# A change to a kernel

A Trainium2 kernel in raw Bass. Each change is traced through the code before it is run; then its result is given, and at the end why.

## The inputs

From the reference program:

~~~python
D_MODEL = 1024
BATCH = 1
SEQ = 1024
DEPTH = 1
N_MIXERS = 2
POOL_EXPAND = 2
D_POOL = POOL_EXPAND * D_MODEL
POOL_WINDOWS = (2, 4, 8, 16)
N_POOL_GROUPS = len(POOL_WINDOWS)
POOL_GROUP = D_POOL // N_POOL_GROUPS
HEAD_DIM = 64
N_HEADS = D_MODEL // HEAD_DIM
N_KV = 4
HPG = N_HEADS // N_KV
D_ATT = N_HEADS * HEAD_DIM
D_KV = N_KV * HEAD_DIM
N_BRANCH = 3
CMP_BLOCK = 32
CMP_STRIDE = 16
CMP_HIDDEN = 4 * HEAD_DIM
SEL_BLOCK = 64
SEL_TOPN = 8
WINDOW = 256
Q_BLOCK = 64
NSA_SPLITS = (D_ATT, D_KV, D_KV, D_KV, D_KV, D_KV, D_KV, D_ATT, N_BRANCH * N_HEADS)
NSA_VALUE_SLOTS = (2, 4, 6)
D_NSA_IN = sum(NSA_SPLITS)
N_POOL_LAYERS = (DEPTH + N_MIXERS - 1) // N_MIXERS
N_NSA_LAYERS = DEPTH // N_MIXERS
DN_ALPHA = (2.0 * DEPTH) ** 0.25
DN_BETA = (8.0 * DEPTH) ** -0.25
LN_EPS = 1e-5
NEG_INF = -1e30
FORCE_SCORE = 1e9
DEPTH_2 = 2
GRID_W = 64
CTX_LEN = 256
N_HEADS_2 = D_MODEL // HEAD_DIM
A_KV_HEADS = 4
A_GROUPS = N_HEADS_2 // A_KV_HEADS
A_WINDOW = 128
A_BLOCK = 128
def setup_inputs(seed=0):
    out = dict(first_inputs(seed))
    for name, value in second_inputs(seed + 1).items():
        if name != "x":
            out[name + "_2"] = value
    return out
def setup_inputs(seed=0):
    import zlib
    import numpy as np
    out = dict(_drawn_inputs(seed))
    spreads = {}
    factors = {'ln_b': 2.734,
     'pool_scale': 79.561,
     'b_ada_2': 8.0,
     'a_sink_2': 44.691,
     'b_rel_bias_2': 4.474,
     'ctx_2': 2.864}
    for name, (base, spread) in spreads.items():
        noise = np.random.default_rng([zlib.crc32(name.encode()), seed]).standard_normal(out[name].shape)
        drawn = base * np.exp(spread * noise) if base else spread * noise
        out[name] = __import__('jax').numpy.asarray(drawn.astype(out[name].dtype))
    for name, factor in factors.items():
        out[name] = (out[name] * factor).astype(out[name].dtype)
    return out
~~~

## The kernel

This version passes the check below. Parts that the changes do not touch are left out, as marked.

~~~python
from collections import namedtuple
from contextlib import ExitStack
import numpy as np
import concourse.bass as bass
from concourse import mybir
F32 = mybir.dt.float32
F32R = mybir.dt.float32r
ALU = mybir.AluOpType
ACT = mybir.ActivationFunctionType
P = 128
D = 1024
S = 1024
C = 256
TC = S + C
KT = D // P
HALF = 512
# ... lines 17 to 21 left out
LN_EPS = 1e-5
ALPHA_1 = 2.0 ** 0.25
ALPHA_2 = 4.0 ** 0.25
MASKED = -1e30
NO_MAX = 3e38
SLOTS = 4
GROUPS = 4
WINDOWS = (2, 4, 8, 16)
PAD = 16
W_SLOTS = 3
L1_UNITS = 14
L1_CHUNKS = 8 * 2 + 2 * 4 + 4 * 4
ADA_UNITS = 48
OUT_AGAIN = ((0, 1, 3, 4, 5, 6, 7), (3, 4, 5, 6, 7))
OUT_UNITS = tuple(KT + len(again) for again in OUT_AGAIN)
L1_LAST = (GROUPS - 1) * L1_UNITS
A_UNIT = GROUPS * L1_UNITS + 4
AO_UNIT = A_UNIT + 20
B_UNIT = AO_UNIT + OUT_UNITS[0]
BO_UNIT = B_UNIT + 4 * PAIRS
ALL_UNITS = BO_UNIT + OUT_UNITS[1]
UNIT_SRC = list(range(GROUPS * L1_UNITS)) + list(range(L1_LAST + 10, L1_LAST + 14))
UNIT_SRC += range(GROUPS * L1_UNITS, GROUPS * L1_UNITS + 20 + KT)
A_OUT = UNIT_SRC[-1] + 1 - KT
UNIT_SRC += [A_OUT + o for o in OUT_AGAIN[0]] + list(range(A_OUT + KT, A_OUT + KT + 4 * PAIRS + KT))
UNIT_SRC += [A_OUT + KT + 4 * PAIRS + o for o in OUT_AGAIN[1]]
assert len(UNIT_SRC) == ALL_UNITS
LAT_CHUNKS = [(0, HALF), (HALF, HALF)]
ALL_CHUNKS = LAT_CHUNKS + [(S, C)]
# ... lines 51 to 56 stand in the diff
LN0 = (0, 8, 18)
GRID = 64
ROWS = S // GRID
KEY_COL = (0, 8, 24, 32)
COL_TYPE = (0, 1, 1, 2)
KEY_ROWS, KEY_COLS = 12, 32
LAT_KEYS = KEY_ROWS * KEY_COLS
KEYS = LAT_KEYS + C
KEY_TILES = KEYS // P
TAB_R, TAB_C = 23, 63
TAB_RUN = TAB_R * TAB_C - (7 * TAB_C + 15)
TAB_ROWS = 16
B_BUILDS = 6
LAST_BIAS_USE = ((1, 6), (1, 7), (0, 0), (0, 2), (0, 3), (0, 4))
TILES = (S // P + C // P, S // P)
TILE0 = (0, PAIRS * TILES[0])
STEP0 = tuple(2 * t for t in TILE0)
B_STEPS = 2 * TILES[1]
V_TILE, V_TURNS, V_TILES = (0, 3), (2, 3), (S // P + C // P, 18)
STAGED = PAIRS - 2
A_PLAN = [[("k", 0), ("q", 0), ("v", 0), ("g", 0), ("t", 0)], [("q", 1), ("g", 1)], [("q", 2), ("k", 1), ("g", 2)],
          [("q", 3), ("v", 1), ("g", 3)]] + [[("q", j), ("g", j)] for j in range(4, PAIRS)]
B_PLAN = [[(kind, 0) for kind in "qkvgt"]] + [[(kind, j) for kind in "vqkg"] for j in range(1, PAIRS)]
PLANS = (A_PLAN, B_PLAN)
ROPES = [part for stage in A_PLAN for part in stage if part[0] in "qk"]
A_START = [("k", 2), ("q", 2), ("k", 0), ("v", 2), ("q", 0), ("v", 0), ("k", 1), ("q", 1), ("v", 1)] + [("g", n) for n in range(3)] + [("t", n) for n in range(3)]
B_START = [("q", 0), ("k", 0), ("v", 0), ("k", 2), ("v", 2), ("q", 1), ("k", 1), ("v", 1), ("g", 0), ("g", 1)]
B_START += [("t", n) for n in range(5)]
STARTS = (A_START, B_START)
Chunk = namedtuple("Chunk", "index kind pair n unit t0 tn k0 steps")
def lay_out(layer, unit, index):
    turns = ([(0, 4), (4, 4), (8, 2)], [(0, 4), (4, 4), (8, 4), (12, 4), (16, 2)])[layer]
    stages = []
    for stage in PLANS[layer]:
        row = []
        for kind, pair in stage:
            if kind == "t":
                row += [Chunk(0, kind, pair, n, None, t0, tn, 0, tn) for n, (t0, tn) in enumerate(turns)]
            else:
                spans = LAT_CHUNKS if layer == 1 and kind in "qg" else ALL_CHUNKS
                row += [Chunk(0, kind, pair, n, unit, t0, tn, 0, KT) for n, (t0, tn) in enumerate(spans)]
# ... lines 98 to 104 left out
def out_chunks(layer, unit, index):
# ... lines 106 to 111 left out
    return [Chunk(index + i, kind, o, n, unit + u, *ALL_CHUNKS[n], k0, steps) for i, (kind, o, n, u, k0, steps) in enumerate(row)]
# ... lines 113 to 159 left out
def in_parts(row, parts):
    cost = [(c, k, c.tn * 0.00134 if c.kind != "t" else 0.11) for c in row for k in range(c.steps)]
# ... lines 162 to 195 left out
class Chain:
    def __init__(self, eng, sem):
        self.eng, self.sem, self.base = eng, sem, 0
    def __call__(self, ins):
        ins.then_inc(self.sem, 1)
        self.base += 1
        self.eng.wait_ge(self.sem, self.base)
def build(nc, a):
    ctx = ExitStack()
    sems = {}
    def sem(name):
        sems[name] = ctx.enter_context(nc.semaphore(name))
        return sems[name]
# ... lines 209 to 229 left out
    par = sb("par", [P, 12, KT])
# ... lines 231 to 246 left out
    act_buf = sb("act_buf", [P, KT, TC])
# ... lines 248 to 259 left out
    def gate_tile(n):
        if n < 2:
            return sz01[:, n, :].rearrange("p (a b) -> p a b", b=C)
        return act_buf[:, 4 * (n - 2):4 * (n - 2) + 4, S:TC]
# ... lines 264 to 268 left out
    u_tmp = sb("u_tmp", [P, MOD_SLOTS, HALF], offset=after_u)
# ... lines 270 to 311 left out
    b_vt = sb("b_vt", [P, 18 * P])
    bias = sb("bias", [P, 2, 2, KEYS])
    tab = [sb("tab0", [P, TAB_ROWS * TAB_C], offset=ada_at), sb("tab1", [P, TAB_ROWS * TAB_C])]
    psum = ctx.enter_context(nc.psum_tensor("psum", [P, 8 * HALF], F32))
    def bank(n, count=1):
        return psum[:, n * HALF:(n + count) * HALF]
    pj = [bank(6), bank(7)]
    ps_first = [bank(4), bank(5)]
    ps_score = [bank(0, 2), bank(2, 2)]
    ps_pt = [bank(4), bank(5)]
    ps_out = bank(3)[:, HALF - P:HALF]
    ps_rows = [bank(2 * n, 2) for n in range(ROW_SLOTS)]
    ps_back = bank(4, 2)
    c_silu = [bank(2 * who, 2) for who in range(2)]
    ada_products = bank(4, 2)
    residual = [nc.dram_tensor(f"residual{n}", [KT, P, TC if n == 0 else S], F32, kind="Internal").ap()
                for n in range(2)]
    staged = [nc.dram_tensor(f"staged{n}", [STAGED, P, TC if n == 0 else S], F32, kind="Internal").ap()
              for n in range(2)]
    w_loaded = [sem(f"w_loaded{n}") for n in range(W_SLOTS)]
    w_hi_done, w_split = sem("w_hi_done"), sem("w_split")
    ada_loaded, ada_done = sem("ada_loaded"), sem("ada_done")
    last_done = sem("last_done")
    pj_done, pj_free = sem("pj_done"), [sem("pj_free0"), sem("pj_free1")]
    const_loaded, ctx_loaded = sem("const_loaded"), sem("ctx_loaded")
    x_loaded = [sem(f"x_loaded{k}") for k in range(KT)]
    u_first = sem("u_first")
    x_hi_done, x_split, x_scaled, c_ready = sem("x_hi_done"), sem("x_split"), sem("x_scaled"), sem("c_ready")
    u_used, m_split, g_hi_done, g_split = sem("u_used"), sem("m_split"), sem("g_hi_done"), sem("g_split")
# ... lines 341 to 346 stand in the diff
    early_loaded = sem("early_loaded")
    rope_loaded, mask_loaded, rows_loaded = sem("rope_loaded"), sem("mask_loaded"), sem("rows_loaded")
    rope_turned, rope_scaled = sem("rope_turned"), sem("rope_scaled")
    rope_added, rows_hi = sem("rope_added"), sem("rows_hi")
    q_split, k_split, b_hi_done = sem("q_split"), sem("k_split"), sem("b_hi_done")
    tab_loaded, bias_ready = sem("tab_loaded"), sem("bias_ready")
    score_done, logit_done, prob_done = sem("score_done"), sem("logit_done"), sem("prob_done")
    rec_done, prob_scaled = sem("rec_done"), sem("prob_scaled")
    pt_done, pt_act, pt_dve = sem("pt_done"), sem("pt_act"), sem("pt_dve")
    pv_done, gate_tanh, gated = sem("pv_done"), sem("gate_tanh"), sem("gated")
    y_stored, y_loaded = sem("y_stored"), [sem(f"y_loaded{k}") for k in range(STAGED)]
    y_more, y_late_hi, y_late = [sem(f"y_more{k}") for k in range(STAGED)], sem("y_late_hi"), sem("y_late")
    y_hi_done, y_split, y_split_pool = sem("y_hi_done"), sem("y_split"), sem("y_split_pool")
    out_scaled, out_ready, last_ready = sem("out_scaled"), sem("out_ready"), sem("last_ready")
    out_stored = [sem(f"out_stored{s}") for s in range(OUT_SLOTS)]
    dve_step, pool_step = sem("dve_step"), sem("pool_step")
    block = ctx.enter_context(nc.Block())
    def start_at_one(eng, ready, value, signals):
        for s in signals:
            eng.wait_ge(ready, value).then_inc(s, 1)
    def after(eng, signal, count):
        return eng.wait_ge(signal, count + 1)
    def consumed(eng, c):
        after(eng, pj_free[c.index % 2], c.index // 2 + 1)
    def one(ap):
        return ap.rearrange("a p n -> (a p) n")
    def col(t, n, lo=None, hi=None):
        lo, hi = lo or 0, hi or t.shape[2]
        return t[:, bass.ds(n, 1), lo:hi].rearrange("p a n -> p (a n)")
# ... lines 376 to 406 left out
    def y_spans(layer):
        return ((ALL_CHUNKS[0], ALL_CHUNKS[2], ALL_CHUNKS[1]), LAT_CHUNKS)[layer]
    def mod_count(layer, ch):
        return len(MODS[0]) * layer + KT * (MOD_ORDER[layer].index(ch) + 1)
# ... lines 411 to 415 left out
    def _(sp):
# ... lines 417 to 426 left out
        for k in range(KT):
            if k < W_SLOTS:
                load_unit(k)
            sp.dma_start(act_buf[:, k, 0:S], a["x_t"][:, k, :]).then_inc(x_loaded[k], 16)
        load_ada(0)
        for g in range(GROUPS):
            for u in range(L1_UNITS + (4 if g == GROUPS - 1 else 0)):
# ... lines 434 to 438 left out
                if g == GROUPS - 1 and u == 9:
                    sp.wait_ge(g_split, 8 * GROUPS)
                    sp.dma_start(act_buf[:, :, S:TC], a["ctx_t"]).then_inc(ctx_loaded, 16)
# ... lines 442 to 444 left out
        def store_residual(layer, n):
            t0, tn = ALL_CHUNKS[MOD_ORDER[layer][n]] if layer == 0 else LAT_CHUNKS[n]
            sp.wait_ge(res_ready, KT * (3 * layer + n + 1))
            sp.dma_start(residual[layer][:, :, t0:t0 + tn].rearrange("k p n -> p k n"), act_buf[:, :, t0:t0 + tn]).then_inc(res_stored, 16)
# ... lines 449 to 452 left out
        def load_y(layer, loaded, spans, chunks):
            sp.wait_ge(pj_done, chunks)
            sp.wait_ge(y_stored, 16 * STAGED * (layer + 1))
            for k in range(STAGED):
                for t0, tn in spans:
                    sp.dma_start(y_all[:, k, t0:t0 + tn], staged[layer][k, :, t0:t0 + tn]).then_inc(loaded[k], 16)
# ... lines 459 to 462 left out
        def load_res(layer, i):
            for c in RES[layer][i]:
                sp.dma_start(res[:, i % 2, c.t0:c.t0 + c.tn], residual[layer][c.pair, :, c.t0:c.t0 + c.tn]).then_inc(
# ... lines 466 to 524 left out
            for h in range(2):
                load_tab(sp, j + 1, h)
            load_unit(n + 2)
            if j < STAGED:
                load_unit(n + 3)
                store_y(1, j)
        load_y(1, y_loaded, Y_FIRST[1], BO_CHUNK - 1)
        load_early(1)
        load_unit(BO_UNIT + 2)
        load_y(1, y_more, LAT_CHUNKS[1:], BO_CHUNK)
        load_out(1)
        for i in range(3, S // P - 1):
            store_out(i)
        store_last()
        for s in range(OUT_SLOTS):
            sp.wait_ge(out_stored[s], 16 * (S // P // OUT_SLOTS + (s == OUT_SLOTS - 1)))
        sp.wait_ge(res_stored, 16 * 5)
        sp.wait_ge(y_stored, 16 * 2 * STAGED)
    @block.gpsimd
    def _(pool):
        step = Chain(pool, pool_step)
        def split(n):
            slot = n % W_SLOTS
            pool.wait_ge(w_loaded[slot], 16 * (n // W_SLOTS + 1))
            pool.tensor_copy(w_hi[:, slot, :], w_raw[:, slot, :]).then_inc(w_hi_done, 1)
            pool.wait_ge(w_hi_done, n + 1)
            pool.tensor_tensor(w_lo[:, slot, :], w_raw[:, slot, :], w_hi[:, slot, :].bitcast(F32),
                               ALU.subtract).then_inc(w_split, 1)
        def residuals(layer, ch):
            t0, tn = ALL_CHUNKS[ch]
            for k in range(KT):
                pool.wait_ge(mod_done, mod_count(layer, ch) - KT + k + 1)
                x = act_buf[:, k, t0:t0 + tn]
                if ch == 2:
                    ins = pool.tensor_scalar(x, x, ALPHA_2, None, ALU.mult)
                else:
                    ins = pool.tensor_scalar(x, x, par[:, 4 + 6 * layer, k:k + 1], par[:, 5 + 6 * layer, k:k + 1],
                                             ALU.mult, ALU.add)
                ins.then_inc(res_ready, 1)
        def root(ln, i):
            n = LN0[ln] + i
            s = slice(n % ROW_SLOTS, n % ROW_SLOTS + 1)
            pool.wait_ge(ln_var, n + 1)
            if n >= ROW_SLOTS:
                pool.wait_ge(ln_norm, n - ROW_SLOTS + 1)
            pool.tensor_tensor(rstd[:, s], var_eps[:, s], minus_half[:, :], ALU.pow).then_inc(ln_rstd, 1)
        step(pool.memset(minus_half[:, :], -0.5))
        for n in range(A_UNIT - 2):
            split(n)
        root(0, 0)
        split(A_UNIT - 2)
        root(0, 1)
        root(0, 2)
        split(A_UNIT - 1)
        root(0, 3)
        split(A_UNIT)
        split(A_UNIT + 1)
        root(0, 4)
        root(0, 5)
        split(A_UNIT + 2)
        root(0, 6)
        root(0, 7)
        def rope(kind, pair):
            n, raw = ROPES.index((kind, pair)), a_raw[kind, pair]
            pool.wait_ge(rope_turned, n + 1)
            pool.tensor_tensor(a_swap[:, :], a_swap[:, :], rope_sin[:, :], ALU.mult).then_inc(rope_scaled, 1)
            if pair:
                pool.tensor_tensor(raw[:, 0:S], raw[:, 0:S], rope_cos[:, :], ALU.mult).then_inc(rope_scaled, 1)
        def split_y(layer, *pairs):
            for k in pairs:
# ... lines 595 to 600 left out
                for t0, tn in Y_FIRST[layer]:
                    ins = pool.tensor_copy(u_hi[:, k, t0:t0 + tn], src[:, t0:t0 + tn])
# ... lines 603 to 612 left out
        for ch in MOD_ORDER[0]:
            residuals(0, ch)
# ... lines 615 to 622 left out
        for k in POOL_LOW[0]:
            pool.wait_ge(y_hi_done, k + 1)
            for t0, tn in Y_FIRST[0]:
                ins = pool.tensor_tensor(u_lo[:, k, t0:t0 + tn], y_all[:, k, t0:t0 + tn], u_hi[:, k, t0:t0 + tn].bitcast(F32),
# ... lines 627 to 631 left out
        pool.memset(bias[:, :, :, LAT_KEYS:KEYS], 0.0).then_inc(pool_step, 1)
# ... lines 633 to 644 left out
        def bias_tile(j, b):
# ... lines 646 to 649 left out
            for h in range(2):
# ... lines 651 to 654 left out
                dst = bias[:, h, slot, 0:LAT_KEYS].rearrange("p (r c) -> p r c", c=KEY_COLS)
                cm = col_mask[:, kind, :].rearrange("p (a c) -> p a c", a=1).to_broadcast([P, KEY_ROWS, KEY_COLS])
                rm = row_mask[:, half, :].rearrange("p (r a) -> p r a", a=1).to_broadcast([P, KEY_ROWS, KEY_COLS])
                step(pool.tensor_tensor(dst, src, cm, ALU.add))
                pool.tensor_tensor(dst, dst, rm, ALU.add).then_inc(bias_ready, 1)
# ... lines 660 to 692 left out
        def add_row(t):
            pool.wait_ge(out_scaled, t + 1)
            out = out_tile[:, t % OUT_SLOTS, :]
            pool.tensor_tensor(out, out, b_row[:, :], ALU.add).then_inc(out_ready, 1)
# ... lines 697 to 708 left out
    def _(pe):
# ... lines 710 to 720 left out
        def to_rows(ln, i):
            n, t = LN0[ln] + i, LN_TILES[ln][i]
            if n >= ROW_SLOTS:
                pe.wait_ge(ln_norm, n - ROW_SLOTS + 1)
            turn_tiles(ps_rows[n % ROW_SLOTS], [act_buf[:, k, t * P:(t + 1) * P] for k in range(KT)]).then_inc(ln_turned, 1)
        def to_columns(ln, i):
            n = LN0[ln] + i
            pe.wait_ge(ln_norm, n + 1)
            if n:
                pe.wait_ge(ln_stored, n)
# ... lines 731 to 784 left out
        def work(layer, part):
            for c, lo, hi in part:
# ... lines 787 to 791 left out
                if c.kind == "t":
# ... lines 793 to 796 left out
                    for t in range(c.t0 + lo, c.t0 + hi):
                        mm = pe.transpose(out[:, (t - c.t0) * P:(t - c.t0 + 1) * P], rows[:, t * P:(t + 1) * P], ident[:, :])
                else:
                    slot = c.unit % W_SLOTS
                    for n in range(lo, hi):
                        k = c.k0 + n
                        w = slice(k * P, (k + 1) * P)
                        mm = product(out[:, 0:c.tn], (w_hi[:, slot, w], w_lo[:, slot, w]),
                                     (u_hi[:, k, c.t0:c.t0 + c.tn], u_lo[:, k, c.t0:c.t0 + c.tn]), n == 0, n == c.steps - 1)
# ... lines 806 to 876 left out
        def project(layer, row, n, lo=0, hi=KT):
            c = row[n]
            ch = [t0 for t0, _ in ALL_CHUNKS].index(c.t0)
            if c.t0 in [d.t0 for d in row[:n]]:
                work(layer, [(c, lo, hi)])
                return
            for k in range(lo, hi):
                pe.wait_ge(mod_split, mod_count(layer, ch) - KT + k + 1)
# ... lines 885 to 960 left out
        def last_pair_there(layer, c):
            if c.t0 == HALF:
                pe.wait_ge(y_late, (KT - 1) * (layer + 1))
            pe.wait_ge(y_split, LOW_COUNT[0] * layer + KT - len(POOL_LOW[layer]) + [t0 for t0, _ in y_spans(layer)].index(c.t0))
        def last_step(layer, c):
# ... lines 966 to 968 left out
            product(bank(c.index % 4)[:, 0:c.tn], (w_hi[:, slot, w], w_lo[:, slot, w]),
                    (u_hi[:, c.k0, c.t0:c.t0 + c.tn], u_lo[:, c.k0, c.t0:c.t0 + c.tn]), True, True).then_inc(last_done, 1)
# ... lines 971 to 1010 left out
    def _(act):
# ... lines 1012 to 1021 left out
        for k in range(KT):
            act.wait_ge(x_loaded[k], 16)
            act.activation(x_hi[:, k, :], act_buf[:, k, 0:S], ACT.Copy).then_inc(x_hi_done, 1)
        act.wait_ge(const_loaded, 16 * len(loads))
        for who in range(2):
            act.activation(c_silu[who], c_in[:, who, :], ACT.Silu).then_inc(c_ready, 1)
        for g in range(GROUPS):
            for i in range(4):
                if i >= 2:
                    after(act, u_used, g * 4 + i - 1)
                elif g == 0 and i == 1:
                    act.wait_ge(c_ready, 2)
                for h in range(2):
                    wait_chunk(l1_chunk(g, "u", i, h))
                    src, signal = (ps_first[h], u_first) if g == 0 and i == 1 else (pj[h], pj_free[h])
                    act.activation(u_pad[i % 2][:, PAD + h * HALF:PAD + (h + 1) * HALF], src, ACT.Copy).then_inc(signal, 1)
                for k in range(2 * i, 2 * i + 2) if g == 0 else ():
                    act.wait_ge(x_split, k + 1)
                    act.activation(act_buf[:, k, 0:S], act_buf[:, k, 0:S], ACT.Copy, scale=ALPHA_1).then_inc(x_scaled, 1)
            for i in range(4):
                for h in range(2):
                    wait_chunk(l1_chunk(g, "z", i, h))
                    act.activation(gate_tile(i)[:, 2 * h:2 * h + 2, :], pj[h].rearrange("p (a b) -> p a b", b=C),
                                   ACT.Silu).then_inc(pj_free[h], 1)
            for n in range(8):
                i, h = n // 2, n % 2
                after(act, pj_free[h], l1_chunk(g, "m", i, h) // 2 + 1)
                act.activation(g_hi[:, i, h * HALF:(h + 1) * HALF].rearrange("p (a b) -> p a b", b=C),
                               gate_tile(i)[:, 2 * h:2 * h + 2, :], ACT.Copy).then_inc(g_hi_done, 1)
        def modulate(layer, ch, *ks):
            t0, tn = ALL_CHUNKS[ch]
# ... lines 1053 to 1063 stand in the diff
            act.wait_ge(ln_back, n + 1)
            act.activation(act_buf[:, :, t * P:(t + 1) * P].rearrange("p k (h n) -> p k h n", n=HD), from_halves(ps_back),
                           ACT.Copy).then_inc(ln_stored, 1)
            if settle:
                act.wait_ge(ln_stored, n + 1)
        def normalise(n, scaled):
            s = n % ROW_SLOTS
            act.wait_ge(ln_scaled, scaled)
            if n >= 2:
                act.wait_ge(ln_back, n - 1)
            act.activation(by_halves(x_hat[:, n % 2, :]), from_halves(ps_rows[s]), ACT.Identity, scale=rstd[:, s:s + 1],
                           bias=neg_mean[:, s:s + 1]).then_inc(ln_norm, 1)
        def take(layer, c):
            span, src = slice(c.t0, c.t0 + c.tn), pj[c.index % 2][:, 0:c.tn]
            if c.kind in "tpo":
                return
            act.wait_ge(pj_done, c.index + 1)
            if c.kind == "g":
                y = y_buf[layer][c.pair % 2]
                if c.n == 0 and c.pair >= 2:
                    act.wait_ge(y_stored, 16 * (STAGED * layer + c.pair - 1))
                elif c.n == 0 and c.pair == 0:
                    act.wait_ge(res_stored, 16 * (3 + 2 * layer))
                act.activation(y[:, span], src, ACT.Tanh, scale=0.5).then_inc(gate_tanh, 1)
            elif layer == 0:
                if c.n == 0 and c.kind == "q" and c.pair:
                    act.wait_ge(q_split, c.pair)
                elif c.n == 0 and c.kind in "kv" and c.pair:
                    act.wait_ge(k_split, c.pair + (c.kind == "v"))
                raw = a_raw[c.kind, c.pair]
                act.activation(raw[:, span], src, ACT.Copy, scale=Q_SCALE if c.kind == "q" else 1.0).then_inc(
# ... lines 1095 to 1099 left out
            elif c.kind == "k":
                act.activation(bk[c.pair % 2][0][:, span], src, ACT.Copy, scale=Q_SCALE).then_inc(b_hi_done, 1)
# ... lines 1102 to 1114 left out
        def probs(layer, g, h):
# ... lines 1116 to 1119 left out
            act.activation(lg[:, c0:end], lg[:, c0 + 1:end + 1], ACT.Exp, scale=-1.0,
                           bias=neg_max[:, n:n + 1], accum_out=row_sum[:, n:n + 1]).then_inc(prob_done, 1)
        def divide(layer, g, h):
# ... lines 1123 to 1126 left out
            act.activation(pr, pr, ACT.Copy, scale=row_rec[:, n:n + 1]).then_inc(prob_scaled, 1)
# ... lines 1128 to 1135 left out
                v = bv[(pair + 1) % 2] if layer == 1 else av[1]
                act.activation(v[:, tiles, 0:HD], ps_pt[0][:, n * HD:(n + V_TURNS[layer]) * HD].rearrange(
                    "p (t d) -> p t d", d=HD), ACT.Copy)
            act.activation(prob_t[:, g % 2, h, 0:n, 0:HD], ps_pt[0][:, 0:n * HD].rearrange("p (t q) -> p t q", q=HD),
                           ACT.Copy).then_inc(pt_act, 1)
        def first_probs(layer):
            for h in range(2):
                probs(layer, TILE0[layer], h)
            for h in range(2):
                divide(layer, TILE0[layer], h)
        def high_rows(kind):
            act.wait_ge(rope_added, "kq".index(kind) + 1)
            act.activation((aq if kind == "q" else ak)[0][0][:, :], a_raw[kind, 0][:, :], ACT.Copy).then_inc(rows_hi, 1)
        def rest_of_start(layer, n):
            row = STAGES[layer][0]
            last_gate = [c for c in row if c.kind == "g"][-1]
            for c in row[n:]:
                if c is last_gate:
                    first_probs(layer)
                take(layer, c)
                if layer == 0 and c.n == 1 and c.kind in "qv":
                    high_rows("kq"["qv".index(c.kind)])
        def start_a():
            row = STAGES[0][0]
            take(0, row[0])
            modulate(0, 0, 4)
            normalise(4, 5)
            modulate(0, 0, 5)
# ... lines 1164 to 1173 stand in the diff
            take(0, row[3])
            store_columns(0, 7, settle=True)
            modulate(0, 1, *range(4))
            take(0, row[4])
            modulate(0, 1, *range(4, KT))
            rest_of_start(0, 5)
        def start_b():
            row = STAGES[1][0]
# ... lines 1182 to 1187 stand in the diff
            modulate(1, 1, 0, 1)
            take(1, row[2])
            modulate(1, 1, 2)
            take(1, row[3])
            modulate(1, 1, *range(3, KT))
            rest_of_start(1, 4)
        def attention(layer):
            first, end = TILE0[layer], TILE0[layer] + PAIRS * TILES[layer]
            for g in range(first, end):
                pair, t, _ = steps_of(layer, g)
                more = g + 1 < end
                if g > first:
                    take_probs(layer, g - 1, 1)
                take_probs(layer, g, 0)
                if more:
                    probs(layer, g + 1, 0)
                    probs(layer, g + 1, 1)
                    divide(layer, g + 1, 0)
                for c in ended(PARTS[layer][pair][t]):
                    take(layer, c)
                if more:
                    divide(layer, g + 1, 1)
            take_probs(layer, end - 1, 1)
        def split_last(layer):
            act.wait_ge(gated, TILE0[layer] + PAIRS * TILES[layer])
            for t0, tn in y_spans(layer):
                act.activation(u_hi[:, KT - 1, t0:t0 + tn], y_buf[layer][(KT - 1) % 2][:, t0:t0 + tn], ACT.Copy).then_inc(y_hi_done, 1)
        def normalise_last(i):
            place = (LN0[2] + i) % ROW_SLOTS
            act.wait_ge(ln_scaled, KT + i + 1)
            if i >= 2:
                act.wait_ge(out_scaled, i - 1)
            act.activation(by_halves(x_hat[:, i % 2, :]), from_halves(ps_rows[place]), ACT.Identity, scale=rstd[:, place:place + 1],
                           bias=neg_mean[:, place:place + 1]).then_inc(ln_norm, 1)
        act.wait_ge(par_ready, 2)
        act.wait_ge(ctx_loaded, 16)
        act.wait_ge(pj_done, l1_chunk(GROUPS - 1, "m", 3, 1) + 1)
        modulate(0, 2, *range(KT))
        for i in range(4):
            normalise(i, i + 1)
            if i:
                store_columns(0, i - 1)
        store_columns(0, 3, settle=True)
        modulate(0, 0, *range(4))
        start_a()
        attention(0)
        split_last(0)
        for i in range(4):
            store_columns(1, i, settle=i == 3)
        modulate(1, 0, *range(4))
# ... lines 1238 to 1244 stand in the diff
        for i in range(S // P):
            normalise_last(i)
    @block.vector
    def _(dve):
        step = Chain(dve, dve_step)
        def wait_chunk(c):
            dve.wait_ge(pj_done, c + 1)
        start_at_one(dve, x_loaded[0], 16, (ada_done, u_used))
        for k in range(KT):
            dve.wait_ge(x_hi_done, k + 1)
            dve.tensor_tensor(x_lo[:, k, :], act_buf[:, k, 0:S], x_hi[:, k, :].bitcast(F32), ALU.subtract).then_inc(x_split, 1)
        dve.wait_ge(const_loaded, 16 * 7)
        step(dve.tensor_scalar(sink_neg[:, :], sink_neg[:, :], -1.0, None, ALU.mult))
        def window(g, i):
            w = WINDOWS[g]
            for h in range(2):
                if g == 0 and i == 1:
                    dve.wait_ge(u_first, 2)
                else:
                    after(dve, pj_free[h], l1_chunk(g, "u", i, h) // 2 + (2 if g == 0 and i == 0 else 1))
            u = u_pad[i % 2]
            src, lo, sh = u, 0, 1
            for n in range(g + 1):
                dst = win[n % 2]
                lo += sh
                step(dve.tensor_tensor(dst[:, lo:PAD + S], src[:, lo:PAD + S], src[:, lo - sh:PAD + S - sh], ALU.add))
                src, sh = dst, 2 * sh
            step(dve.tensor_tensor(src[:, PAD:2 * PAD], src[:, PAD:2 * PAD], corr[:, g, :], ALU.mult))
            m = win[(g + 1) % 2]
            dve.scalar_tensor_tensor(m[:, PAD:], src[:, PAD:], 1.0 / w, u[:, PAD:], ALU.mult,
# ... lines 1275 to 1279 left out
        def modulation(n):
            dve.wait_ge(ada_loaded, 16 * (n + 1))
            dve.wait_ge(c_ready, 2)
            for who in range(2):
                ins = dve.tensor_tensor_reduce(ada_products, w_ada[:, :], c_silu[who], 1.0, b_ada[:, n:n + 1], ALU.mult, ALU.add,
# ... lines 1285 to 1289 left out
        def factors():
            after(dve, ada_done, ADA_UNITS)
            for layer, g, b in ((0, ln_g1, ln_b1), (1, ln_g2, ln_b2)):
                n, q = 24 * layer, 6 * layer
                for who in range(2):
                    shift, scale = ada[:, n:n + KT, who], ada[:, n + KT:n + 2 * KT, who]
                    f, o = par[:, q + 2 * who, :], par[:, q + 2 * who + 1, :]
                    if layer == 0 and who == 1:
                        step(dve.tensor_scalar(f, scale, 1.0, None, ALU.add))
                        step(dve.tensor_copy(o, shift))
                        continue
                    step(dve.tensor_scalar(f, scale, 1.0, None, ALU.add))
                    step(dve.tensor_tensor(o, f, b, ALU.mult))
                    step(dve.tensor_tensor(o, o, shift, ALU.add))
                    step(dve.tensor_tensor(f, f, g, ALU.mult))
                step(dve.tensor_scalar(par[:, q + 4, :], g, ALPHA_2, None, ALU.mult))
                dve.tensor_scalar(par[:, q + 5, :], b, ALPHA_2, None, ALU.mult).then_inc(par_ready, 1)
# ... lines 1307 to 1313 left out
        def add_y(g, o, h):
            wait_chunk(l1_chunk(g, "y", o, h))
            y, l = act_buf[:, o, h * HALF:(h + 1) * HALF], l1_chunk(g, "y", o, h) % 2
            dve.tensor_tensor(y, pj[l], y, ALU.add).then_inc(pj_free[l], 1)
        for g in range(GROUPS):
# ... lines 1319 to 1331 left out
            for n in range(8):
# ... lines 1333 to 1335 left out
                dve.scalar_tensor_tensor(gt, pj[h].rearrange("p (a b) -> p a b", b=C), pool_scale[:, 4 * g + i:4 * g + i + 1],
                                         gt, ALU.mult, ALU.mult).then_inc(pj_free[h], 1)
# ... lines 1338 to 1348 left out
                        add_y(g, o, h)
                    if o % 2 and o < KT:
                        modulation(ada0 + 10 + o // 2)
        def statistics(n):
            s, rows = n % ROW_SLOTS, ps_rows[n % ROW_SLOTS]
            dve.wait_ge(ln_turned, n + 1)
            dve.bn_stats(stats[:, s, 0:6], rows[:, 0:HALF])
            step(dve.bn_stats(stats[:, s, 6:12], rows[:, HALF:D]))
            step(dve.bn_aggr(mean_var[:, s, :], stats[:, s, :]))
            dve.tensor_scalar(var_eps[:, s:s + 1], mean_var[:, s, 1:2], LN_EPS, None, ALU.add).then_inc(ln_var, 1)
        def scales(n):
            s = n % ROW_SLOTS
            dve.wait_ge(ln_rstd, n + 1)
            dve.tensor_scalar(neg_mean[:, s:s + 1], mean_var[:, s, 0:1], rstd[:, s:s + 1], -1.0, ALU.mult,
                              ALU.mult).then_inc(ln_scaled, 1)
        def normalise(ln, i):
            n = LN0[ln] + i
            s = n % ROW_SLOTS
            statistics(n)
            dve.wait_ge(ln_rstd, n + 1)
            if n >= 2:
                dve.wait_ge(ln_back, n - 1)
            dve.tensor_scalar(by_halves(x_hat[:, n % 2, :]), from_halves(ps_rows[s]), mean_var[:, s, 0:1], rstd[:, s:s + 1], ALU.subtract,
                              ALU.mult).then_inc(ln_norm, 1)
        def low_part(layer, ch, *ks):
            t0, tn = ALL_CHUNKS[ch]
            for k in ks:
                n = mod_count(layer, ch) - KT + k
# ... lines 1377 to 1382 stand in the diff
                dve.wait_ge(rows_loaded, 16 * 2)
            dve.wait_ge(ln_norm, n + 1)
            if i >= OUT_SLOTS:
                dve.wait_ge(out_stored[i % OUT_SLOTS], 16)
            out = out_tile[:, i % OUT_SLOTS, :]
            if i < S // P - 1:
                dve.tensor_tensor(out, x_hat[:, place, :], g_row[:, :], ALU.mult).then_inc(out_scaled, 1)
                return
            for h in range(2):
                half = slice(h * HALF, (h + 1) * HALF)
                step(dve.tensor_tensor(out[:, half], x_hat[:, place, half], g_row[:, half], ALU.mult))
                dve.tensor_tensor(out[:, half], out[:, half], b_row[:, half], ALU.add).then_inc(last_ready, 1)
        swap = [(n + 16) % 32 for n in range(32)]
        def turn_rope(kind, pair):
            raw = a_raw[kind, pair]
            for c in CHUNKS[0][kind, pair][0:2]:
                consumed(dve, c)
            dve.stream_shuffle(a_swap[:, :], raw[:, 0:S], swap).then_inc(rope_turned, 1)
        def by_cosine(kind, pair):
            raw = a_raw[kind, pair]
            dve.wait_ge(rope_loaded, 16 * 2)
            step(dve.tensor_tensor(raw[:, 0:S], raw[:, 0:S], rope_cos[:, :], ALU.mult))
        def add_rope(kind, pair):
            raw = a_raw[kind, pair]
            dve.wait_ge(rope_scaled, rope_count(ROPES.index((kind, pair))))
            ins = dve.tensor_tensor(raw[:, 0:S], raw[:, 0:S], a_swap[:, :], ALU.add)
            if (kind, pair) in ROPES[:2]:
                ins.then_inc(rope_added, 1)
# ... lines 1411 to 1425 left out
        def rope_due(pair, n):
            for part, (turn, add, split) in rope_times(pair).items():
                if n == turn:
                    turn_rope(*part)
                if n == add:
# ... lines 1431 to 1433 left out
        def take(layer, c):
            span, src, free = slice(c.t0, c.t0 + c.tn), pj[c.index % 2][:, 0:c.tn], pj_free[c.index % 2]
            if c.kind == "p":
                residual_sum(layer, c)
            elif c.kind == "t":
                dve.wait_ge(pj_done, c.index + 1)
                v = av[c.pair] if layer == 0 else bv[c.pair % 2]
                dve.tensor_copy(v[:, c.t0:c.t0 + c.tn, :], pj[c.index % 2][:, 0:c.tn * P].rearrange(
                    "p (t n) -> p t n", n=P)).then_inc(free, 1)
            elif c.kind == "g":
                dve.wait_ge(gate_tanh, GATE_COUNT[c.index])
                y = y_buf[layer][c.pair % 2][:, span]
                dve.scalar_tensor_tensor(y, y, 1.0, src, ALU.add, ALU.mult).then_inc(free, 1)
# ... lines 1447 to 1451 left out
            elif layer == 1 and c.kind == "k":
                dve.wait_ge(b_hi_done, HI_COUNT[c.index])
                hi, lo = (x[:, span] for x in bk[c.pair % 2])
                dve.scalar_tensor_tensor(lo, src, Q_SCALE, hi.bitcast(F32), ALU.mult, ALU.subtract).then_inc(free, 1)
        def logit(layer, g, h):
# ... lines 1457 to 1461 left out
            if layer == 0:
                start, m0 = sink_neg[:, 2 * pair + h:2 * pair + h + 1], a_tile(t)[3]
                add = a_mask[:, m0:m0 + KEYS - c0]
                if t < 2:
                    step(dve.tensor_copy(logits[n][:, KEYS + 1:KEYS + 2], start))
            else:
                b = 3 * (t // 4) + COL_TYPE[t % 4]
                start, add = NO_MAX, bias[:, h, b % 2, :]
                dve.wait_ge(bias_ready, pair * (2 * B_BUILDS) + (2 * b + h + 1))
            dve.wait_ge(score_done, s + 1)
            dve.tensor_tensor_reduce(logits[n][:, c0 + 1:KEYS + 1], ps_score[h][:, P + c0:P + KEYS], add, -1.0,
                                     start, ALU.add, ALU.min, neg_max[:, n:n + 1]).then_inc(logit_done, 1)
# ... lines 1474 to 1490 left out
        def gate_output(layer, g):
# ... lines 1492 to 1497 left out
            dve.scalar_tensor_tensor(y, out, 0.5, y, ALU.mult, ALU.mult).then_inc(gated, 1)
        def low_y(layer, k, n=0):
            dve.wait_ge(y_hi_done, (KT - 1 + len(ALL_CHUNKS)) * layer + k + n + 1)
            src = y_all[:, k, :] if k < STAGED else y_buf[layer][k % 2]
            for t0, tn in Y_FIRST[layer] if k < KT - 1 else y_spans(layer)[n:n + 1]:
                ins = dve.tensor_tensor(u_lo[:, k, t0:t0 + tn], src[:, t0:t0 + tn], u_hi[:, k, t0:t0 + tn].bitcast(F32), ALU.subtract)
# ... lines 1504 to 1508 left out
        def rest_of_start(layer, n):
            row = STAGES[layer][0]
            last_gate = [c for c in row if c.kind == "g"][-1]
            for c in row[n:]:
                if c is last_gate:
                    dve.wait_ge(res_stored, 16 * (3 + 2 * layer))
                    if layer == 0:
                        dve.wait_ge(mask_loaded, 16)
                    for h in range(2):
                        logit(layer, TILE0[layer], h)
                    for h in range(2):
                        invert(TILE0[layer], h)
                take(layer, c)
                if layer == 0 and c.kind in "qk" and c.n == 1:
                    turn_rope(c.kind, c.pair)
                    by_cosine(c.kind, c.pair)
                    if c.kind == "q":
                        low_rows("k")
                    add_rope(c.kind, c.pair)
                    if c.kind == "q":
                        low_rows("q")
        def start_a():
            low_part(0, 0, 1, 2, 3)
            for n, lows in enumerate(((4,), (5,), (6, 7), ())):
                statistics(4 + n)
                scales(4 + n)
                low_part(0, 0, *lows)
            low_part(0, 1, *range(KT))
            rest_of_start(0, 3)
# ... lines 1538 to 1553 stand in the diff
            for g in range(first, end):
                pair, t, _ = steps_of(layer, g)
                more = g + 1 < end
                if g > first:
                    take_probs(layer, g - 1, 1)
                if more:
                    logit(layer, g + 1, 0)
                take_probs(layer, g, 0)
                if more:
                    logit(layer, g + 1, 1)
                    invert(g + 1, 0)
                    invert(g + 1, 1)
                if pair == PAIRS - 1:
                    lows = ({1: (0,), 2: (2,), 3: (4,), 4: (6,)}, {1: (0,), 2: (1, 2), 3: (3, 4), 4: (5, 6)})[layer]
                    for k in lows.get(t, ()):
                        low_y(layer, k)
                    late = ({5: (0,), 6: (1, 2), 7: (3, 4), 8: (5, 6)}, {5: (0, 1, 2, 3), 6: (4, 5, 6)})[layer]
                    for k in late.get(t, ()):
                        low_late(layer, k)
                if layer == 0:
                    rope_due(pair, t)
                for c in ended(PARTS[layer][pair][t]):
                    take(layer, c)
                if g > first:
                    gate_output(layer, g - 1)
            take_probs(layer, end - 1, 1)
            gate_output(layer, end - 1)
            for n in range(len(y_spans(layer))):
                low_y(layer, KT - 1, n)
        def residual_sum(layer, c):
            o, span = c.pair, slice(c.t0, c.t0 + c.tn)
            add = out = early[layer][:, o % 2, span]
            if c.kind == "p":
                dve.wait_ge(early_loaded, 32 * (layer + 1))
            else:
                out = act_buf[:, o, span]
            if c.kind == "o":
                place, count = RES_PLACE[c.index]
                dve.wait_ge(res_loaded[place], count)
                add = res[:, place, span]
            g = ada[:, 24 * layer + 16 + o, c.n // 2:c.n // 2 + 1]
            if c.kind == "r":
                dve.wait_ge(last_done, c.index + 1)
                dve.scalar_tensor_tensor(out, bank(c.index % 4)[:, 0:c.tn], g, add, ALU.mult, ALU.add)
                return
            dve.wait_ge(pj_done, c.index + 1)
            dve.scalar_tensor_tensor(out, pj[c.index % 2][:, 0:c.tn], g, add, ALU.mult, ALU.add).then_inc(pj_free[c.index % 2], 1)
        def output_sums(layer):
# ... lines 1602 to 1608 left out
            for i, c in enumerate(AGAIN[layer]):
                if layer == 0 and i:
                    normalise(1, i - 1)
                if layer == 1 and i >= 2:
                    normalise_last(i - 2)
                if layer == 1 and i:
                    statistics(LN0[2] + i - 1)
                if layer == 0 and i == 5:
                    low_part(1, 0, 0, 1)
                residual_sum(layer, c)
                if layer == 1 and i:
                    scales(LN0[2] + i - 1)
                if layer == 0 and i >= 5:
                    low_part(1, 0, *((2, 3), (4, 5, 6, 7))[i - 5])
        g = GROUPS - 1
        for o in range(KT):
            add_y(g, o, 0)
            if o >= 4:
                low_part(0, 2, *range((0, 1, 3, 5, 8)[o - 4], (0, 1, 3, 5, 8)[o - 3]))
        for o in range(KT):
# ... lines 1629 to 1632 left out
            if o == 6:
                low_part(0, 0, 0)
# ... lines 1635 to 1640 left out
        statistics(LN0[2] + 4)
        normalise_last(3)
        scales(LN0[2] + 4)
        for i in range(4, S // P):
            if i + 1 < S // P:
                statistics(LN0[2] + i + 1)
            normalise_last(i)
            if i + 1 < S // P:
                scales(LN0[2] + i + 1)
# ... lines 1650 to 1702 left out
    before, behind = (np.where(seen, 0, MASKED) for seen in (col[None] >= p[:, None], col[None] <= p[:, None]))
# ... lines 1704 to 1739 left out
~~~

## The check

Each version is built for the chip and then run in the instruction-level simulator with its race detector on. The run must end, and the outputs must be finite and agree with the reference within bounds. A version can fail by a data race, a semaphore race, a deadlock, NaN or inf, wrong values, a read of memory that it has not written, or a refusal by the build. The simulator fills memory that was never written with NaN and refuses most reads of bytes that still belong to an earlier tile.

## Change 1, to the kernel above

~~~diff
--- before.py
+++ after.py
@@ -51,6 +51,7 @@
 MOD_ORDER = ((2, 0, 1), (0, 2, 1))
 MODS = tuple([(ch, k) for ch in order for k in range(KT)] for order in MOD_ORDER)
 MOD_SLOTS = 4
+VECTOR_MOD = (1, 3, 5, 7)
 ROW_SLOTS = 2
 OUT_SLOTS = 4
 LN_TILES = (list(range(8)), [0, 1, 2, 3, 8, 9, 4, 5, 6, 7], list(range(8)))
@@ -341,6 +342,7 @@
     ln_var, ln_rstd = sem("ln_var"), sem("ln_rstd")
     ln_turned, ln_scaled, ln_norm, ln_back, ln_stored = sem("ln_turned"), sem("ln_scaled"), sem("ln_norm"), sem("ln_back"), sem("ln_stored")
     par_ready = sem("par_ready")
+    tmp_ready = sem("tmp_ready")
     mod_done, mod_split = sem("mod_done"), sem("mod_split")
     res_ready, res_stored = sem("res_ready"), sem("res_stored")
     res_loaded = [sem("res_loaded0"), sem("res_loaded1")]
@@ -1053,11 +1055,12 @@
             q = 6 * layer + (2 if ch == 2 else 0)
             for k in ks:
                 n = mod_count(layer, ch) - KT + k
-                if n >= MOD_SLOTS:
+                if n >= MOD_SLOTS and not (layer == 1 and ch == 1 and k in VECTOR_MOD):
                     act.wait_ge(mod_split, n - MOD_SLOTS + 1)
                 f, o = par[:, q, k:k + 1], par[:, q + 1, k:k + 1]
                 x = act_buf[:, k, t0:t0 + tn]
-                act.activation(u_tmp[:, n % MOD_SLOTS, 0:tn], x, ACT.Identity, scale=f, bias=o)
+                if not (layer == 1 and ch == 1 and k in VECTOR_MOD):
+                    act.activation(u_tmp[:, n % MOD_SLOTS, 0:tn], x, ACT.Identity, scale=f, bias=o)
                 act.activation(u_hi[:, k, t0:t0 + tn], x, ACT.Identity, scale=f, bias=o).then_inc(mod_done, 1)
         def store_columns(ln, i, settle=False):
             n, t = LN0[ln] + i, LN_TILES[ln][i]
@@ -1164,10 +1167,9 @@
             take(0, row[1])
             store_columns(0, 4)
             normalise(5, 6)
-            modulate(0, 0, 6)
+            modulate(0, 0, 6, 7)
             store_columns(0, 5)
             normalise(6, 7)
-            modulate(0, 0, 7)
             take(0, row[2])
             store_columns(0, 6)
             normalise(7, 8)
@@ -1182,6 +1184,7 @@
             take(1, row[0])
             store_columns(1, 6)
             store_columns(1, 7)
+            modulate(1, 2, *range(4, KT))
             take(1, row[1])
             store_columns(1, 8)
             store_columns(1, 9, settle=True)
@@ -1238,7 +1241,7 @@
         store_columns(1, 4)
         modulate(1, 0, *range(4, KT))
         store_columns(1, 5, settle=True)
-        modulate(1, 2, *range(KT))
+        modulate(1, 2, *range(4))
         start_b()
         attention(1)
         split_last(1)
@@ -1377,6 +1380,16 @@
                 dve.wait_ge(mod_done, n + 1)
                 dve.tensor_tensor(u_lo[:, k, t0:t0 + tn], u_tmp[:, n % MOD_SLOTS, 0:tn], u_hi[:, k, t0:t0 + tn].bitcast(F32),
                                   ALU.subtract).then_inc(mod_split, 1)
+        def modulated(k):
+            n, (t0, tn) = mod_count(1, 1) - KT + k, ALL_CHUNKS[1]
+            dve.wait_ge(mod_split, n - MOD_SLOTS + 1)
+            if k == VECTOR_MOD[0]:
+                dve.wait_ge(ln_stored, LN0[1] + len(LN_TILES[1]))
+            dve.tensor_scalar(u_tmp[:, n % MOD_SLOTS, 0:tn], act_buf[:, k, t0:t0 + tn], par[:, 6, k:k + 1], par[:, 7, k:k + 1],
+                              ALU.mult, ALU.add).then_inc(tmp_ready, 1)
+        def low_after_tmp(k):
+            dve.wait_ge(tmp_ready, VECTOR_MOD.index(k) + 1)
+            low_part(1, 1, k)
         def normalise_last(i):
             n, place = LN0[2] + i, i % 2
             if i == 0:
@@ -1538,16 +1551,26 @@
         def start_b():
             row = STAGES[1][0]
             normalise(1, 6)
+            normalise(1, 7)
             low_part(1, 2, *range(4))
-            normalise(1, 7)
             normalise(1, 8)
             take(1, row[0])
+            normalise(1, 9)
             low_part(1, 2, *range(4, KT))
-            normalise(1, 9)
             take(1, row[1])
-            low_part(1, 1, 0, 1, 2)
+            modulated(1)
+            low_part(1, 1, 0)
+            low_after_tmp(1)
+            modulated(3)
+            low_part(1, 1, 2)
             take(1, row[3])
-            low_part(1, 1, *range(3, KT))
+            low_after_tmp(3)
+            modulated(5)
+            low_part(1, 1, 4)
+            low_after_tmp(5)
+            modulated(7)
+            low_part(1, 1, 6)
+            low_after_tmp(7)
             rest_of_start(1, 4)
         def attention(layer):
             first, end = TILE0[layer], TILE0[layer] + PAIRS * TILES[layer]
~~~

### Trace

1. The diff, in order.
   - `VECTOR_MOD = (1, 3, 5, 7)` and semaphore `tmp_ready` are new.
   - `modulate`: for layer 1, chunk 1, odd k, ACT drops the `mod_split` wait and the `u_tmp` write. It keeps the `u_hi` write and `mod_done`.
   - `start_a`, ACT: `modulate(0, 0, 7)` moves ahead of `store_columns(0, 5)` and `normalise(6, 7)`.
   - `start_b`, ACT, and the code before it: `modulate(1, 2, ...)` is split into k 0..3 before and k 4..7 after `store_columns(1, 7)`.
   - DVE gains `modulated(k)` (reads `act_buf`, `par` rows 6 and 7, writes `u_tmp`) and `low_after_tmp(k)`.
   - `start_b`, DVE: `normalise(1, 7)` and `normalise(1, 9)` move earlier, and the chunk 1 low parts are interleaved with `modulated`.

2. Counts. `MOD_ORDER[1]` is (0, 2, 1), so `mod_count(1, 0)` = 24+8 = 32, `mod_count(1, 2)` = 40, `mod_count(1, 1)` = 48. For chunk 1, n = 40+k. The u_tmp slots n % 4 are 1, 3, 1, 3 for k = 1, 3, 5, 7 and 0, 2, 0, 2 for even k. ACT still increments `mod_done` once per k and DVE `mod_split` once per k, so every threshold keeps its count.

3. Operands and values. DVE reads `par[:, 6, k:k + 1]` and `par[:, 7, k:k + 1]`; ACT for layer 1, chunk 1 has q = 6, hence the same two rows. They were written by chained steps in `factors`. `[P,1]` fp32 scalars and SBUF fp32 operands are legal for the Vector engine. The DVE expression may round differently from ACT's fused one, but only by fp32 rounding, and `u_lo` is tmp minus `u_hi`, so the pair still represents the value. No numeric concern follows.

4. Is `u_tmp` safe? `modulated(1)`, n = 41, waits `mod_split` >= 38, met once n = 37 in slot 1 has been read. `modulated(5)`, n = 45, waits 42, that is the low part of k = 1. `modulated(7)`, n = 47, waits 44, the low part of k = 3. The reader waits `tmp_ready` 1, 2, 3, 4 before `low_part`. The Trainium skill warns that a DVE read after write needs a semaphore even on the same engine; this one has it. The slots close.

5. Does ACT's moved `modulate(0, 0, 7)` block? n = 8+7 = 15, wait `mod_split` >= 12. DVE's `start_a` opens with `low_part(0, 0, 1, 2, 3)`, which brings it to 12 without needing later ACT work. It reads columns 0..511, tiles 0..3, stored with `settle=True` at i = 3. Closed.

6. Does the `start_b` reordering deadlock? DVE `normalise(1, 7)`, n = 15, waits `ln_back` >= 14, which needs `ln_stored` >= 13, from ACT's `store_columns(1, 4)` before `start_b`. `normalise(1, 8)` needs `ln_back` 15 and so `ln_stored` 14, from store 5. `normalise(1, 9)` needs `ln_back` 16 and so `ln_stored` 15, from store 6, which ACT reaches after `take(1, row[0])`. ACT's k = 4..7 of chunk 2 wait `mod_split` 33..36, produced by DVE's low parts 0..3 before `normalise(1, 8)`. DVE's low parts 4..7 wait `mod_done` 37..40, given by ACT after store 7. Some PE lines are left out, but chunk index 3 (`k`, 2) cannot be entered before row[1] frees its pj bank. No circle appears.

7. The chunk 1 sequence. ACT k = 0 waits `mod_split` 37, k = 2 waits 39, k = 4 waits 41, k = 6 waits 43. DVE after `take(1, row[1])` has 40. `modulated(1)` waits `ln_stored` >= 8+10 = 18, given by the settled store 9. `low_part(1, 1, 0)` needs `mod_done` 41, `low_after_tmp(1)` 42, k = 2 needs 43, then k = 3..7 need 44..48. ACT issues each without a later DVE result. No hang.

8. Who else touches the bytes now read by DVE? Pool's `residuals` does
   `pool.wait_ge(mod_done, mod_count(layer, ch) - KT + k + 1)` and then `pool.tensor_scalar(x, x, par[:, 4 + 6 * layer, ...` with `x = act_buf[:, k, t0:t0 + tn]`, in place. For layer 1, chunk 1 that must run: `store_residual` waits `res_ready` >= KT*(3*layer+n+1) = 40 for n = 1 and stores `LAT_CHUNKS[1]`. Before the change, both readers of x were ACT instructions, and `mod_done` was attached to the second. Now `mod_done` covers only the `u_hi` read. Does something else hold Pool until `modulated(k)` has read?

9. k = 7 by hand. ACT's last wait is `mod_split` >= 43 at k = 6, met after `low_part(1, 1, 2)`. It then writes `u_hi` for k = 6 and k = 7 and `mod_done` reaches 48. Pool's wait for k = 7 is 40-... = 48-8+7+1 = 48, so it may overwrite `act_buf[:, 7, 512:1024]`. DVE, at `mod_split` 43, still has to run `take(1, row[3])`, `low_after_tmp(3)`, `modulated(5)`, `low_part(1, 1, 4)`, `low_after_tmp(5)` and only then `modulated(7)`. The read comes well after Pool is allowed to write. `tmp_ready` is waited on by DVE alone in the diff, so it does not reach Pool.

10. k = 3 and k = 5. `mod_done` 44 and 46 release Pool; ACT's latest split waits are 39 and 41. `modulated(3)` follows `low_after_tmp(1)`, and `modulated(5)` follows `low_after_tmp(3)`. Neither precedes its Pool write through any printed wait. For k = 1, DVE and ACT both start after store 9, again with no edge from DVE to Pool.

11. Could Pool's place in its program order it anyway? Its call for layer 1, chunk 1 is among left-out lines 660 to 692. A preceding `split` of the fourth B unit would need the q slot freed, which needs `mod_split` 48 and would close the hazard; that cannot be read. In layer 0 the printed calls follow the root calls, with `mod_done` as the only printed guard in `residuals`. ACT and DVE both wait `res_stored` 16*5 before the last gate, so the residual is wanted before the start stage ends.

12. Effect if met: a late `modulated(7)` would compute u_tmp from the residual-scaled x, and u_lo would carry a large difference, giving wrong values too. The unordered accesses would be reported before the output comparison.

13. Weighing. Slots, counts, scalars and waits for progress all close. The remaining fault is the read of `act_buf[:, k, 512:1024]` on DVE against Pool's in-place residual write, released by a `mod_done` that no longer implies the read. The forecast is a data race, with the unprinted place of Pool's call as the main doubt.

Verdict before the run: it fails with a data race (chance of passing: 20 in 100).

### Result

The version failed with a data race.

~~~text
RaceCondition: Single-core race (core 0)
WRITE(act_buf_70) without proper synchronization with prior op READ(act_buf_70) which is DVE instruction #1462, but this WRITE is only synchronized with DVE instructions through #1457.
Prior Instruction I-24283 : DVE TensorScalarPtr wait:S[ln_stored]>=18 out=[dt.float32@u_tmp_85_set+512:[[2048, 128], [1, 512]]] in=[dt.float32@act_buf_70_set+1792:[[10240, 128], [1, 512]], dt.float32@par_55_set+49:[[96, 128], [1, 1]], dt.float32@par_55_set+57:[[96, 128], [1, 1]]] op0=AluOpType.mult reverse0=False op1=AluOpType.add reverse1=False apply_transpose=False is_tensor_scalar_addr=False is_scalar_tensor_tensor=False is_tensor_tensor_scan=False negate_second_output=False  update:S[tmp_ready]++1
Current Instruction I-1327 :  PL TensorScalarPtr wait:S[mod_done]>=42 out=[dt.float32@act_buf_70_set+1792:[[10240, 128], [1, 512]]] in=[dt.float32@act_buf_70_set+1792:[[10240, 128], [1, 512]], dt.float32@par_55_set+81:[[96, 128], [1, 1]], dt.float32@par_55_set+89:[[96, 128], [1, 1]]] op0=AluOpType.mult reverse0=False op1=AluOpType.add reverse1=False apply_transpose=False is_tensor_scalar_addr=False is_scalar_tensor_tensor=False is_tensor_tensor_scan=False negate_second_output=False  update:S[res_ready]++1
~~~

## Trying a fix

Steps 8 and 10 found it: `act_buf` +1792 is k = 1, columns 512 onward. DVE's `modulated(1)` reads it; Pool's write waits only `mod_done` >= 42. Pool must also wait `tmp_ready` for each k in `VECTOR_MOD`, which mends k = 3, 5 and 7 too.

~~~diff
--- before.py
+++ after.py
@@ -557,4 +557,6 @@
             for k in range(KT):
                 pool.wait_ge(mod_done, mod_count(layer, ch) - KT + k + 1)
+                if layer == 1 and ch == 1 and k in VECTOR_MOD:
+                    pool.wait_ge(tmp_ready, VECTOR_MOD.index(k) + 1)
                 x = act_buf[:, k, t0:t0 + tn]
                 if ch == 2:
~~~

Counts 1 to 4 order each Pool write after the matching DVE read, while `mod_done` still covers ACT's read. The new risk is a circle through Pool. ACT already takes `row[3]` before `mod_done` 44, and `modulated(7)` needs only `row[3]` and `mod_done` up to 46, so no new Pool work appears necessary. A second race behind the first, perhaps on left-out lines, remains the main doubt. Chance of passing: 87 in 100.

The patched version passed the check.

The run confirms the patch under the simulator's race detector; the patched version was not run on a chip. It cures the fault: Pool's write at odd k of that chunk now follows DVE's read. Pool, and `store_residual` after it, now waits on DVE through `modulated(7)`, an order that the moved reads require. The forecast's view that no new Pool work was needed rested partly on left-out Pool lines; the run met no deadlock.

## Why change 1 failed

The rule, borne out by the message and the code, is that a write over bytes must be ordered, directly or through a chain, after every earlier read of them. Before the change both readers of x were ACT instructions, and `mod_done` sat on the second; the queue is strict FIFO by the Trainium skill's PSUM page. A chip is exposed too, since the skill's overview calls unsynced access by two engines a real hazard.

The trace in hindsight. The forecast was right. Step 8 decided it, by asking whether `mod_done` still covers the read that moved to DVE; steps 9 and 10 followed it through all four k. The reported pair is k = 1, which step 10 treats briefly. Step 11 rested on left-out lines: it guessed that a preceding `split` might close the hazard through `mod_split` 48. The message settles that doubt for k = 1. The patched version keeps the slots, counts and `start_b` order of steps 4 to 7, and its pass supports their closing in the simulator.

To carry over. When a read moves to another engine, find every later writer of those bytes, in place or not, and check that it is still ordered after the moved read, directly or through a chain. A semaphore that orders the new producer with its own consumer does not by itself order that overwriter.
